# A change to a kernel

A Trainium2 kernel in raw Bass. Each change is traced through the code before it is run; then its result is given, and at the end why.

## The inputs

From the reference program:

~~~python
D_MODEL = 1024
BATCH = 1
SEQ = 256
DEPTH = 2
N_MIXERS = 2
N_A_LAYERS = (DEPTH + 1) // 2
N_B_LAYERS = DEPTH // 2
GLA_HEADS = 4
GLA_DK = (D_MODEL // 2) // GLA_HEADS
GLA_DV = D_MODEL // GLA_HEADS
GLA_GATE_RANK = 16
GLA_GATE_NORM = 16.0
GLA_CHUNK = 64
GLA_QK = GLA_HEADS * GLA_DK
GLA_V = GLA_HEADS * GLA_DV
GLA_IN = 2 * GLA_QK + 2 * GLA_V + 2 * GLA_GATE_RANK
DIFF_HEADS = 8
DIFF_DH = D_MODEL // DIFF_HEADS // 2
DIFF_QK = DIFF_HEADS * 2 * DIFF_DH
DIFF_V = DIFF_HEADS * 2 * DIFF_DH
DIFF_IN = 2 * DIFF_QK + DIFF_V
Q_BLOCK = 128
REL_BUCKETS = 32
REL_MAX_DIST = 128
D_FF = 2816
EPS = 1e-6
DEPTH_2 = 1
CTX_LEN = 256
GRID_W = 64
ATT_HEADS = 8
ATT_KV_HEADS = 2
ATT_GROUP = ATT_HEADS // ATT_KV_HEADS
ATT_HEAD_DIM = 64
WINDOW = 128
ATT_BLOCK = 128
ROPE_BASE = 10000.0
ROPE_AXIS_DIM = ATT_HEAD_DIM // 2
ML_HEADS = 4
ML_V_DIM = 128
ML_QK_DIM = 64
ML_CHUNK = 64
ML_CONV = 3
ATT_WIDTH = ATT_HEADS * ATT_HEAD_DIM
ATT_KV_WIDTH = ATT_KV_HEADS * ATT_HEAD_DIM
def setup_inputs(seed=0):
    out = dict(first_inputs(seed))
    for name, value in second_inputs(seed + 1).items():
        if name != "x":
            out[name + "_2"] = value
    return out
def setup_inputs(seed=0):
    import zlib
    import numpy as np
    out = dict(_drawn_inputs(seed))
    spreads = {}
    factors = {'gla_o_norm_g': 4.17,
     'diff_qk_norm_g': 4.176,
     'diff_subln_g': 6.499,
     'g_pre_mix_2': 5.955,
     'attn_sink_2': 8.0,
     'g_mlstm_out_2': 36.857,
     'g_post_mix_2': 18.347,
     'g_pre_ffn_2': 10.892,
     'g_post_ffn_2': 19.326}
    for name, (base, spread) in spreads.items():
        noise = np.random.default_rng([zlib.crc32(name.encode()), seed]).standard_normal(out[name].shape)
        drawn = base * np.exp(spread * noise) if base else spread * noise
        out[name] = __import__('jax').numpy.asarray(drawn.astype(out[name].dtype))
    for name, factor in factors.items():
        out[name] = (out[name] * factor).astype(out[name].dtype)
    return out
~~~

## The kernel

This version passes the check below. Parts that the changes do not touch are left out, as marked.

~~~python
from contextlib import ExitStack
import numpy as np
import concourse.bass as bass
from concourse import mybir
F32 = mybir.dt.float32
F32R = mybir.dt.float32r
U8 = mybir.dt.uint8
ALU = mybir.AluOpType
ACT = mybir.ActivationFunctionType
AX = mybir.AxisListType
P = 128
S = 256
D = 1024
KT = D // P
TT = S // P
FF = 2816
EPS = 1e-6
UC = 256
UNIT = KT * UC
RING = 3
NI = FF // UC
# ... lines 22 to 25 left out
AH, AKV, AHD, ATG = 8, 2, 64, 4
MH, MDK, MDV = 4, 64, 128
NEG = -1.0e30
COL_NORM, COL_PREMIX, COL_PREFFN, COL_C, COL_CC, COL_BG = 0, 48, 56, 64, 72, 80
# ... lines 30 to 33 left out
NORM_OF = {"ffn0": 0, "gla": 1, "ffn1": 2, "ffn2": 3, "diff": 4, "ffn3": 5, "mix": 6, "ffn4": 7}
ALL_STAGES = ("ffn0", "gla", "ffn1", "ffn2", "diff", "ffn3", "mix", "ffn4")
ADA_STAGES = ("ffn0", "ffn1", "ffn2")
ADA_WIDTH = 2 * D
def stage_units(name):
    if name in FFN_STAGES:
        return 3 * NI
    return {"gla": 17, "diff": 16, "mix": 14}[name]
def build_blocks(nc, A, C, out, stages=ALL_STAGES, scratch=None):
    with_ada = "mix" in stages
    base, n_units = {}, 0
    for name in stages:
        base[name] = n_units
        n_units += stage_units(name)
    index = {name: k for k, name in enumerate(stages)}
    index_ffn = {name: k for k, name in enumerate(n for n in stages if n in FFN_STAGES)}
# ... lines 50 to 52 left out
    with ctx:
        def sb(name, shape, dt=F32):
            return ctx.enter_context(nc.sbuf_tensor(name, shape, dt))
        sems = {}
        def sem(name):
            if name not in sems:
                sems[name] = ctx.enter_context(nc.semaphore(name))
            return sems[name]
        w_raw = sb("w_raw", [P, RING, UNIT])
        w_hi = sb("w_hi", [P, RING, UNIT], F32R)
        w_lo = sb("w_lo", [P, RING, UNIT], F32R)
        h_hi = sb("h_hi", [P, KT, 2 * S], F32R)
        h_lo = sb("h_lo", [P, KT, 2 * S], F32R)
        x_sb = sb("x_sb", [P, TT, D])
        silu_gate = sb("silu_gate", [P, 2 * S])
        act = sb("act", [P, 2 * S])
        act_hi = sb("act_hi", [P, 2, S], F32R)
        act_lo = sb("act_lo", [P, 2, S], F32R)
        ident = sb("ident", [P, P])
# ... lines 72 to 77 stand in the diff
        minus_half = sb("minus_half", [P, 64])
        level_mask = sb("level_mask", [P, 14, P], U8)
        gate_row = sb("gate_row", [P, 2, D])
        ada_col = sb("ada_col", [P, 3, 2, KT])
        st = sb("st", [P, 192])
        arena_cols = 18736
        arena = sb("arena", [P, arena_cols])
        def region(start, *shape):
            n = int(np.prod(shape))
            assert start + n <= arena_cols, (start, shape)
            view = arena[:, start:start + n]
            if len(shape) == 2:
                return view.rearrange("p (a b) -> p a b", a=shape[0])
            if len(shape) == 3:
                return view.rearrange("p (a b c) -> p a b c", a=shape[0], b=shape[1])
            if len(shape) == 4:
                return view.rearrange("p (a b c d) -> p a b c d", a=shape[0], b=shape[1], c=shape[2])
            return view
        xn = region(0, TT, D)
        acc = ctx.enter_context(nc.psum_tensor("acc", [P, TT, D], F32))
        bank = [ctx.enter_context(nc.psum_tensor(f"bank{n}", [P, 512], F32)) for n in range(4)]
        acc_bank = [acc[:, n // 2, (n % 2) * 512:(n % 2) * 512 + 512] for n in range(4)]
# ... lines 100 to 121 left out
        def next_stage(name):
            k = index[name] + 1
            return stages[k] if k < len(stages) else None
        def split_next_hi(eng, name):
            if next_stage(name):
                for n in range(2):
                    split_hi(eng, base[next_stage(name)] + n)
        def split_next_lo(eng, name):
            if next_stage(name):
                split_lo(eng, base[next_stage(name)])
        def product(pe, out_, a, b, first, last):
            pe.matmul(out_, a[0], b[0], start=first, stop=False)
            pe.matmul(out_, a[0], b[1], start=False, stop=False)
            return pe.matmul(out_, a[1], b[0], start=False, stop=last)
        def transposed_columns(pe, u, outs, tok, n_tok, h_wait=None, col0=0):
            pe.wait_ge(sem("unit_split"), u + 1)
            hi, lo = as_columns(w_hi, u), as_columns(w_lo, u)
            for ct, o in enumerate(outs):
                c = slice(col0 + ct * P, col0 + (ct + 1) * P)
                for k in range(KT):
                    if h_wait is not None and ct == 0:
# ... lines 143 to 147 left out
        def natural_columns(pe, u, outs, tok, h_wait=None, n_cols=UC):
            pe.wait_ge(sem("unit_split"), u + 1)
            hi, lo = as_columns(w_hi, u), as_columns(w_lo, u)
            for t, o in enumerate(outs):
                r = slice(tok + t * P, tok + (t + 1) * P)
                for k in range(KT):
                    if h_wait is not None and t == 0:
# ... lines 155 to 158 left out
        def add_rows(pe, u, left, first, last):
# ... lines 160 to 178 left out
        def norm_gain(name):
            i, j = {"ffn0": (0, 0), "gla": (0, 1), "ffn1": (0, 2), "ffn2": (1, 0), "diff": (1, 1),
                    "ffn3": (1, 2)}[name]
            at = COL_NORM + (i * 3 + j) * KT
            return lambda k: cols[:, at + k:at + k + 1]
        def norms_before(name):
            return sum(2 if n == "mix" else 1 for n in stages[:index[name]])
        def h_ready_before(name):
            return sum({"gla": 16, "diff": 16, "mix": 24}.get(n, 8) for n in stages[:index[name]])
        def norm_place(k):
            return bank[k // 2][:, (k % 2) * S:(k % 2 + 1) * S]
        def norm_vector(dve, n, h0, tok, g, mod=None, x=None, c0=0, unit=None):
            for t in range(TT):
                if t == 1 and unit is not None:
# ... lines 193 to 200 left out
            for k in range(KT):
                flat = norm_place(k)
                if mod is None:
# ... lines 204 to 208 left out
                else:
                    if k % 2 == 0:
                        dve.wait_ge(sem("norm_transposed"), 4 * n + k // 2 + 1)
                    dve.tensor_scalar(h_full[:, k, :], flat, mod[:, 0, k:k + 1], mod[:, 1, k:k + 1], ALU.mult,
                                      ALU.add).then_inc(sem("h_full_ready"), 1)
                    if k >= 2:
                        low(k - 2)
            if mod is not None:
                low(KT - 2)
                low(KT - 1)
        def norm_squares(eng, x, name=None, c0=0):
            for t in range(TT):
                if name is not None:
# ... lines 222 to 224 left out
        def norm_scalar(eng, n, h0, tok, g, mod=None):
            m = mods_before(n)
            for k in range(KT):
                if mod is None:
# ... lines 229 to 236 left out
        def norm_pool(pool, n, c0=0):
            for t in range(TT):
                c, done = slice(c0 + t, c0 + t + 1), 2 * n + t + 1
                pool.wait_ge(sem("norm_squares"), done)
                pool.tensor_scalar(mean_sq[:, c], ssq[:, c], 1.0 / D, EPS, ALU.mult, ALU.add)\
# ... lines 242 to 245 left out
        def keep_warm(pe, count):
            for _ in range(count):
                pe.matmul(bank[3][:, 0:P], ident[:, :], ident[:, :], start=True, stop=True)
        def norm_tensor(pe, n):
            for t in range(TT):
                pe.wait_ge(sem("norm_scaled"), 2 * n + t + 1)
                for k in range(KT):
                    last = pe.transpose(norm_place(k)[:, t * P:(t + 1) * P], xn[:, t, k * P:(k + 1) * P],
                                        ident[:, :])
# ... lines 255 to 257 left out
        def mods_before(n):
            return max(0, n - norms_before("mix")) if with_ada else 0
# ... lines 260 to 267 left out
            d = wd.rearrange("(n k p) c -> p n k c", p=P, k=2)
            return v, d
        def ada_block(name, i):
# ... lines 271 to 278 stand in the diff
                return base[name] + n_stage_units(name) - 1
            step = i + 1 if what == "down" else i
            if step == 0:
# ... lines 282 to 284 left out
        def act_apart(name, i):
            return i == NI - 1 and name != "ffn3"
# ... lines 287 to 290 left out
        def ffn_sync(sp, name):
# ... lines 292 to 296 left out
            for i in range(1, NI):
                gate_up(i)
                load_unit(sp, ffn_unit(name, i - 1, "down"), wd[:, i - 1, :, :])
                if ada_block(name, i) is not None:
                    ada_load(sp, name, ada_block(name, i), i - 1)
            load_unit(sp, ffn_unit(name, NI - 1, "down"), wd[:, NI - 1, :, :])
        def ffn_scalar(eng, name):
            steps = index_ffn[name] * NI
            stage_norm_scalar(eng, name)
            for i in range(NI):
# ... lines 307 to 310 left out
                if i < NI - 1:
# ... lines 312 to 315 left out
                eng.wait_ge(sem("act_ready"), i + steps + 1)
                if i >= 1 and not act_apart(name, i):
                    eng.wait_ge(sem("unit_used"), ffn_unit(name, i - 1, "down") + 1)
# ... lines 319 to 325 stand in the diff
                        eng.wait_ge(sem("mix_loaded"), 16 * MIX_LOADS)
                        norm_squares(eng, mix_ctx, None, 2)
                    elif i in (5, 6):
# ... lines 329 to 332 left out
        def ffn_vector(eng, name):
            steps = index_ffn[name] * NI
            stage_norm_vector(eng, name)
            for i in range(NI):
                split_lo(eng, ffn_unit(name, i + 1, "gate") if i < NI - 1 else ffn_unit(name, i, "down"))
# ... lines 338 to 342 left out
                if i < NI - 1:
                    split_lo(eng, ffn_unit(name, i + 1, "up"))
                eng.wait_ge(sem("act_hi_ready"), i + steps + 1)
                hi, lo = act_pair(name, i)
                eng.tensor_tensor(lo, act_tiles, hi.bitcast(F32), ALU.subtract).then_inc(sem("act_lo_ready"), 1)
                if i < NI - 1:
# ... lines 349 to 362 stand in the diff
            else:
                residual_vector(eng, name, 0.5)
        def residual_vector(eng, name, scale):
            k = index[name]
            for t in range(TT):
                for half in range(2):
# ... lines 369 to 373 left out
                    ins = eng.scalar_tensor_tensor(x_sb[:, t, c], acc[:, t, c], scale, x_sb[:, t, c], ALU.mult,
                                                   ALU.add)
                    if (t, half) == (0, 0):
                        ins.then_inc(sem("x_quarter"), 1)
                ins.then_inc(sem("x_updated"), 1)
        def ffn_tensor(pe, name):
            steps = index_ffn[name] * NI
# ... lines 381 to 387 left out
            for i in range(NI):
# ... lines 389 to 391 left out
                    .then_inc(sem("unit_used"), 1)
                if i:
                    pe.wait_ge(sem("act_ready"), steps + i)
# ... lines 395 to 409 stand in the diff
        GLA_COL = [2 * GLA_QK + 2 * GH * GDV + 2 * GRANK - P, 0, UC, GLA_QK, GLA_QK + UC]
        GLA_COL += [2 * GLA_QK + GH * GDV + n * UC for n in range(4)] + [2 * GLA_QK + n * UC for n in range(4)]
        N_GLA_IN = len(GLA_COL)
# ... lines 413 to 444 left out
        def gla_scalar(eng, name):
            u = base[name]
            stage_norm_scalar(eng, name)
            def unit(n):
# ... lines 449 to 454 left out
                elif n < 5:
# ... lines 456 to 466 left out
            for z in range(8):
                if z % 2 == 0:
                    eng.wait_ge(sem("gla_logits"), z // 2 + 1)
                eng.activation(gla_abs[:, z // 4, (z % 4) * S:(z % 4 + 1) * S],
                               acc_bank[z // 2][:, (z % 2) * S:(z % 2 + 1) * S], ACT.Abs,
                               bias=cols[:, COL_BG + z:COL_BG + z + 1]).then_inc(sem("gla_abs"), 1)
# ... lines 473 to 476 left out
            for d in range(2):
                eng.wait_ge(sem("gla_exp"), d + 1)
                eng.activation(gla_abs[:, d, :], gla_abs[:, d, :], ACT.Ln, bias=1.0).then_inc(sem("gla_softplus"), 1)
# ... lines 480 to 500 left out
        def gla_vector(eng, name):
# ... lines 502 to 521 left out
            for d in range(2):
# ... lines 523 to 528 left out
                for kind in range(2):
                    eng.tensor_tensor_scan(gla_b[:, d, kind, :], gla_reset[:, kind, :], gla_la[:, d, :], 0.0,
                                           ALU.mult, ALU.add).then_inc(sem("gla_sums"), 1)
# ... lines 532 to 618 left out
        def mixer_index(name, n):
            counts = {"gla": 1, "diff": 2, "mix": 1, "ffn4": 1}
            return sum(counts.get(s, 0) for s in stages[:index[name]]) + n
        def mixer_rstd(pool, name, nth, squares, value, n_cols, width):
            pool.wait_ge(squares, value)
            k = mixer_index(name, nth)
            pool.tensor_scalar(mean_sq[:, 0:n_cols], ssq[:, 0:n_cols], 1.0 / width, EPS, ALU.mult, ALU.add)\
# ... lines 626 to 629 left out
        def mixers_before(name):
            return sum(n in ("gla", "diff", "mix") for n in stages[:index[name]])
        def mixer_transpose(pe, name, src, ready):
            ready()
            for b in range(4):
                for k in range(2):
                    for t in range(TT):
                        kk = 2 * b + k
                        last = pe.transpose(bank[b][:, k * S + t * P:k * S + (t + 1) * P],
                                            src[:, t, kk * P:(kk + 1) * P], ident[:, :])
                last.then_inc(sem("mixer_transposed"), 1)
        def mixer_split_scalar(eng, name, scale_of=None):
# ... lines 642 to 647 left out
        def mixer_split_vector(eng, name, scale_of=None):
# ... lines 649 to 662 left out
        def gla_tensor(pe, name):
# ... lines 664 to 666 left out
            def unit(n):
# ... lines 668 to 672 left out
                elif n < 5:
                    last = transposed_columns(pe, u + n, [b[:, 0:S], b[:, S:2 * S]], S, S)
                else:
                    last = natural_columns(pe, u + n, [b[:, 0:UC], b[:, UC:2 * UC]], S)
                last.then_inc(sem("unit_used"), 1)
            unit(0)
# ... lines 679 to 684 stand in the diff
                                 gla_w2[0:32, d, h * GDK:(h + 1) * GDK], gla_lr[0:32, :], start=True, stop=True)
                if z % 2:
                    last.then_inc(sem("gla_logits"), 1)
# ... lines 688 to 697 left out
            for s in range(GLA_STEPS):
# ... lines 699 to 707 left out
                for n, (j, i) in enumerate(pairs):
                    for h in range(GH):
                        last = pe.matmul(acc_bank[2 * (s % 2) + n][:, h * P:(h + 1) * P], w[:, h, j, :], w[:, h, i, :],
# ... lines 711 to 804 left out
        def diff_vector(eng, name):
# ... lines 806 to 839 left out
            def logits(h):
                eng.wait_ge(sem("diff_scores"), h + 1)
                for n in range(4):
                    c, t = n // 2, n % 2
                    eng.tensor_tensor_reduce(out=diff_e[:, h % 2, c, t * S:(t + 1) * S],
                                             in0=acc_bank[2 * (h % 2) + c][:, t * S:(t + 1) * S],
                                             in1=diff_bias[:, h, t, :], scale=1.0, scalar=-3.0e38, op0=ALU.add,
# ... lines 847 to 851 left out
            def combine(h):
# ... lines 853 to 866 left out
                for t in range(TT):
                    eng.wait_ge(sem("diff_e2"), 2 * h + t + 1)
                    c = slice(t * S, (t + 1) * S)
                    eng.scalar_tensor_tensor(diff_p[:, h % 2, c], diff_e[:, h % 2, 0, c], diff_inv[:, h, t:t + 1],
                                             diff_e[:, h % 2, 1, c], ALU.mult, ALU.add)\
# ... lines 872 to 885 left out
            for t in range(TT):
                eng.wait_ge(sem("diff_o_squared"), t + 1)
                eng.tensor_reduce(ssq[:, t * DH:(t + 1) * DH],
                                  diff_osq[:, t * D:(t + 1) * D].rearrange("p (g d) -> p g d", d=P), AX.X, ALU.add)\
# ... lines 890 to 899 left out
        def diff_pool(pool, name):
            stage_norm_pool(pool, name)
            k = index[name]
            for s in stages[:k]:
                if s == "gla":
                    pool.wait_ge(sem("x_updated"), 2 * index[s] + 2)
# ... lines 906 to 923 left out
        def diff_tensor(pe, name):
# ... lines 925 to 930 left out
                    .then_inc(sem("unit_used"), 1)
            for j in range(N_DIFF_IN):
                if j >= 3:
# ... lines 934 to 939 stand in the diff
                if n == 4:
                    pe.wait_ge(sem("diff_scaled_k"), 1)
                    pe.wait_ge(sem("diff_copied"), N_DIFF_IN)
                b = acc_bank[n] if n < 4 else bank[n - 4]
                for hh in range(2):
                    for t in range(TT):
                        c = hh * S + t * P
                        last = pe.transpose(b[:, c:c + P], diff_qkv[:, n, t, hh * P:(hh + 1) * P], ident[:, :])
                last.then_inc(sem("diff_transposed"), 1)
            def scores(h):
# ... lines 950 to 954 left out
                for t in range(TT):
                    for c in range(2):
                        r = slice(c * DDH, (c + 1) * DDH)
                        last = pe.matmul(acc_bank[2 * (h % 2) + c][:, t * S:(t + 1) * S],
# ... lines 959 to 962 left out
            for h in range(DH):
# ... lines 964 to 966 left out
                for k in range(TT):
                    for t in range(TT):
                        last = pe.transpose(bank[h % 2][:, k * S + t * P:k * S + (t + 1) * P],
                                            diff_p[:, h % 2, t * S + k * P:t * S + (k + 1) * P], ident[:, :])
# ... lines 971 to 985 left out
        c_silu = ssq[:, 32:32 + 2 * KT]
        rows_in = region(8192, P)
# ... lines 988 to 995 stand in the diff
            n = block * KT + k
            if n >= 2:
                sp.wait_ge(sem("ada_added"), ada_added_before((n - 2) // KT, (n - 2) % KT + 1))
            if k == 0 and index[name] > 0:
                sp.wait_ge(sem("x_updated"), 2 * index[name])
            c = block * ADA_WIDTH
            sp.dma_start(ada_raw[:, n % 2, :], A["w_ada_2"][0, k * P:(k + 1) * P, c:c + ADA_WIDTH])\
                .then_inc(sem(f"ada_landed{n % 2}"), 16)
        def ada_added_before(block, k):
            return sum(KT * ada_sides(b) for b in range(block)) + k * ada_sides(block)
        def ada_add_vector(eng, block, k):
            n = block * KT + k
            eng.wait_ge(sem(f"ada_landed{n % 2}"), 16 * (n // 2 + 1))
# ... lines 1009 to 1015 stand in the diff
                c = c_silu[:, who * KT + k:who * KT + k + 1]
                if k == 0:
                    eng.tensor_scalar(ada_acc[:, who, :], ada_raw[:, n % 2, :], c, None, ALU.mult)\
                        .then_inc(sem("ada_added"), 1)
# ... lines 1020 to 1047 stand in the diff
                                             cols[:, COL_PREMIX:COL_PREMIX + KT], ALU.add, ALU.mult)\
                        .then_inc(sem("ada_columns"), 1)
            elif block == 1:
                eng.tensor_tensor(gate_col[:, 0, :], first, bias[0], ALU.add).then_inc(sem("ada_columns"), 1)
                eng.tensor_tensor(ada_col[:, 2, 1, :], second, bias[1], ALU.add).then_inc(sem("ada_columns"), 1)
            else:
                eng.tensor_tensor(ada_col[:, 2, 0, :], first, bias[0], ALU.add).then_inc(sem("ada_columns"), 1)
                eng.tensor_tensor(gate_col[:, 1, :], second, bias[1], ALU.add).then_inc(sem("ada_columns"), 1)
                eng.wait_ge(sem("ada_columns"), 10)
                eng.scalar_tensor_tensor(ada_col[:, 2, 0, :], ada_col[:, 2, 0, :], 1.0,
                                         cols[:, COL_PREFFN:COL_PREFFN + KT], ALU.add, ALU.mult)\
                    .then_inc(sem("ada_columns"), 1)
# ... lines 1060 to 1071 stand in the diff
                if n == 1:
                    pe.wait_ge(sem("gates_ready"), 2)
                for half in range(2):
                    rhs = gate_diag[:, n, 4 * half:4 * half + 4, :].rearrange("p k c -> p (k c)")
                    pe.matmul(bank[2 + half][:, :], ones[:, :], rhs, start=True, stop=True)\
                        .then_inc(sem("gate_rows"), 1)
        def gate_rows_scalar(eng):
            for n in range(4):
                eng.wait_ge(sem("gate_rows"), n + 1)
                eng.activation(gate_row[:, n // 2, (n % 2) * 512:(n % 2 + 1) * 512], bank[2 + n % 2][:, :], ACT.Copy)\
                    .then_inc(sem("gates_ready"), 1)
# ... lines 1083 to 1125 left out
        def chained(eng, name, ins):
            chain_count[name] = chain_count.get(name, 0) + 1
            ins.then_inc(sem("chain_" + name), 1)
# ... lines 1129 to 1133 left out
        def copied(what):
            return MIX_COPIES.index(what) + 1
# ... lines 1136 to 1140 left out
            wo = A["w_out_2"][0].rearrange("(n k p) c -> p n k c", p=P, k=2)
            for n in range(4):
                load_unit(sp, u + N_MIX_IN + n, wo[:, n])
# ... lines 1144 to 1151 stand in the diff
                (bands[:, 2 * S:3 * S], C["causal"][:, 1, 1, S:2 * S]),
                (bands[:, 3 * S:3 * S + P], C["causal"][:, 1, 0, 3 * P:4 * P]),
                (att_rope[:, :, :, :].rearrange("p a t c -> p (a t) c"), C["rope"].rearrange("p a t c -> p (a t) c")),
# ... lines 1155 to 1157 left out
            for d in range(2):
                for kind in range(2):
                    at = 8 * d + 4 * kind
                    loads.append((ml_gate_bias[4 * d:4 * d + 4, kind:kind + 1],
                                  A["b_gates_2"][:, at:at + 4].rearrange("l g -> g l")))
# ... lines 1163 to 1165 left out
            for at in (0, S + 1):
                pool.memset(ml_pad[:, :, :, at:at + 1], 0.0).then_inc(sem("ml_padded"), 1)
            norm_pool(pool, norms_before("mix"), 2)
        def ctx_place(k):
            return bank[2 + (k % 4) // 2][:, (k % 2) * S:(k % 2 + 1) * S]
        def ctx_scale_vector(eng):
            n = norms_before("mix")
# ... lines 1173 to 1176 left out
        def ctx_half_tensor(pe, half):
            n = norms_before("mix")
            pe.wait_ge(sem("norm_scaled"), 2 * n + 2)
            if half:
                pe.wait_ge(sem("h_ready"), h_ready_before("mix") + 4)
            for k in range(4 * half, 4 * half + 4):
                for t in range(TT):
                    last = pe.transpose(ctx_place(k)[:, t * P:(t + 1) * P], xn[:, t, k * P:(k + 1) * P], ident[:, :])
                if k % 2:
                    last.then_inc(sem("norm_transposed"), 1)
        def ctx_half_scalar(eng, half):
            m, h0 = mods_before(norms_before("mix")), h_ready_before("mix")
# ... lines 1189 to 1191 left out
        def ctx_half_vector(eng, half):
            n, h0, mod = norms_before("mix"), h_ready_before("mix"), ada_col[:, 1]
# ... lines 1194 to 1197 left out
            for k in range(4 * half, 4 * half + 4):
                if k % 2 == 0:
                    eng.wait_ge(sem("norm_transposed"), 4 * n + k // 2 + 1)
                eng.tensor_scalar(h_full[:, k, :], ctx_place(k), mod[:, 0, k:k + 1], mod[:, 1, k:k + 1], ALU.mult,
                                  ALU.add).then_inc(sem("h_full_ready"), 1)
# ... lines 1203 to 1206 left out
        def mix_pool(pool, name):
# ... lines 1208 to 1211 left out
            for what, wait in (("k", copied("kv")), ("q", copied("q1"))):
                pool.wait_ge(sem("mix_copied"), wait)
                for t in range(TT):
# ... lines 1215 to 1222 left out
                    for f in range(2):
                        ins = pool.tensor_tensor(t4[:, :, :, f, :], v4[:, :, :, 1 - f, :],
                                                 s4[:, :, f, :].unsqueeze(1).broadcast_to([P, nh, 2, 16]), ALU.mult)
                    chained(pool, "rope", ins)
# ... lines 1227 to 1229 left out
                    pool.tensor_tensor(v, v, tmp, ALU.add).then_inc(sem("roped"), 1)
            for h in range(MH):
                c = slice(2 * h, 2 * h + 2)
                pool.wait_ge(sem("ml_sums"), 2 * h + 2)
                pool.tensor_scalar(mean_sq[:, c], ssq[:, c], 1.0 / MDV, EPS, ALU.mult, ALU.add)\
# ... lines 1235 to 1242 left out
        def mix_scalar(eng, name):
# ... lines 1244 to 1271 left out
            eng.activation(ml_t[0:8, :], ml_t[0:8, :], ACT.Ln, bias=1.0).then_inc(sem("ml_softplus"), 1)
# ... lines 1273 to 1282 left out
            eng.activation(att_kt[:, :], acc_bank[2], ACT.Copy).then_inc(sem("att_k_ready"), 1)
# ... lines 1284 to 1323 left out
            def weights(h):
                eng.wait_ge(sem("ml_max_ready"), h + 1)
                for n in range(4):
                    w = ml_w[h % 3][:, n // 2, n % 2, :]
                    eng.activation(w, w, ACT.Exp, bias=ml_neg[:, 4 * h + n:4 * h + n + 1]).then_inc(sem("ml_exps"), 1)
# ... lines 1329 to 1384 left out
        def post_scalar(eng, name):
            for t in range(TT):
                if t == 0:
                    eng.wait_ge(sem("quarter_summed"), 3 * index[name] + 2)
# ... lines 1389 to 1392 left out
        def post_vector(eng, name, which, nth):
            k = posts_before(name)
            eng.wait_ge(sem("mixer_rstd"), mixer_index(name, nth))
            eng.wait_ge(sem("gates_ready"), 4)
# ... lines 1397 to 1403 left out
        def mix_vector(eng, name):
# ... lines 1405 to 1417 left out
            eng.tensor_scalar(ml_f[g8, 0:S], ml_f[g8, 0:S], total_ctx, None, ALU.add).then_inc(sem("ml_sums_ready"), 1)
# ... lines 1419 to 1425 left out
            def convolve(n, o, src):
                for tap in range(3):
# ... lines 1428 to 1432 left out
                    else:
                        eng.scalar_tensor_tensor(o, src(tap), w, o, ALU.mult, ALU.add).then_inc(sem("ml_convolved"), 1)
# ... lines 1435 to 1473 left out
            def decays(h):
# ... lines 1475 to 1491 left out
                for d in range(2):
                    e = slice(4 * h + 2 * d, 4 * h + 2 * d + 2)
                    ins = eng.tensor_tensor(ml_floor[:, e], ml_neg[:, e], ml_fcol[:, d, :, 4 * d + h], ALU.subtract)
                ins.then_inc(sem("ml_max_ready"), 1)
            def scores(h):
# ... lines 1497 to 1510 left out
                for t in range(TT):
                    w = ml_w[h % 3][:, 1, t, :]
                    ins = eng.tensor_scalar(w, w, ml_inv[:, 4 * h + 2 + t:4 * h + 3 + t], None, ALU.mult)
                chained(eng, "ml", ins)
                for t in range(TT):
                    eng.scalar_tensor_tensor(ml_w[h % 3][:, 0, t, :], ml_w[h % 3][:, 0, t, :],
                                             ml_inv[:, 4 * h + t:4 * h + t + 1], ml_w[h % 3][:, 1, t, :], ALU.mult,
                                             ALU.add).then_inc(sem("ml_combined"), 1)
# ... lines 1519 to 1580 left out
        def mix_tensor(pe, name):
# ... lines 1582 to 1586 left out
            pe.wait_ge(sem("x_quarter"), index[name])
            natural_columns(pe, u + MIX_KV, two(acc_bank[0]), 0).then_inc(sem("mix_kv_ctx"), 1)
            norm_tensor(pe, stage_norm(name)[0])
            natural_columns(pe, u + MIX_KV, two(acc_bank[1]), S, h_wait=h0 + KT).then_inc(sem("unit_used"), 1)
            transposed_columns(pe, u + MIX_GATES, [acc_bank[2]], 0, 2 * S).then_inc(sem("unit_used"), 1)
            natural_columns(pe, u + MIX_Q, two(acc_bank[3]), S).then_inc(sem("unit_used"), 1)
# ... lines 1593 to 1600 left out
            for d, rows in enumerate((ml_ff, ml_f)):
                for t in range(TT):
                    at = (2 * d + t) * 8
# ... lines 1604 to 1606 left out
            transposed_columns(pe, u + MIX_MQ, two(acc_bank[1]), S, S).then_inc(sem("unit_used"), 1)
# ... lines 1608 to 1636 left out
            def att_values(h):
# ... lines 1638 to 1642 left out
                for t in range(TT):
                    at = (h % 4) * TT * AHD + t * AHD
# ... lines 1645 to 1783 left out
            eng.dma_start(dst, src).then_inc(sem("small_loaded"), 16)
        def start_sync(sp):
            sp.dma_start(x_sb[:, :, :], A["x"].rearrange("b (t p) d -> p (b t) d", p=P)).then_inc(sem("x_loaded"), 16)
            sp.dma_start(ident[:, :], C["ident"]).then_inc(sem("ident_loaded"), 16)
        def start_scalar(eng):
            for src, at in row_vectors():
                eng.dma_start(rows_in[at:at + src.shape[0], :], src).then_inc(sem("rows_loaded"), 16)
            for j, at in ((0, COL_QG), (1, COL_KG)):
                for c in range(2):
                    eng.dma_start(rows_in[at:at + 1, c * DDH:(c + 1) * DDH], A["diff_qk_norm_g"][0, j:j + 1, :])\
                        .then_inc(sem("rows_loaded"), 16)
            if with_ada:
                eng.dma_start(ada_rows_in[0:48, :], A["b_ada_2"].rearrange("l (k p) -> (l k) p", p=P))\
                    .then_inc(sem("rows_loaded"), 16)
        def start_loads(pool):
            if "diff" in stages:
                pool.dma_start(bucket_in[0:32, :], C["bucket"]).then_inc(sem("bucket_loaded"), 16)
                pool.dma_start(table_in[0:32, :], A["rel_bias_table"]).then_inc(sem("bucket_loaded"), 16)
            if "gla" in stages:
# ... lines 1803 to 1807 left out
        def store_strips(pool):
            if "diff" in stages:
# ... lines 1810 to 1813 left out
        def condition_scalar(eng):
            if with_ada:
                eng.activation(c_silu, cols[:, COL_C:COL_C + 2 * KT], ACT.Silu).then_inc(sem("c_silu_ready"), 1)
        def start_vector(eng):
            eng.memset(minus_half[:, :], -0.5).then_inc(sem("half_set"), 1)
            if "gla" in stages:
                eng.memset(gla_w2[0:32, :, :], 0.0).then_inc(sem("w2_cleared"), 1)
            eng.memset(ones[:, :], 1.0).then_inc(sem("ones_set"), 1)
            eng.wait_ge(sem("rows_transposed"), 1)
            if with_ada:
                eng.tensor_copy(ada_bias[:, :], acc_bank[3][:, P:P + 48])
            eng.tensor_copy(cols[:, :], acc_bank[3][:, 0:NCOLS]).then_inc(sem("cols_ready"), 1)
        def condition_vector(eng):
            if "diff" in stages:
                eng.wait_ge(sem("strips_made"), 1)
                eng.tensor_copy(strip_out[0:DH, :], acc_bank[2][0:DH, :]).then_inc(sem("strips_copied"), 1)
        def start_tensor(pe):
            pe.wait_ge(sem("ident_loaded"), 16)
            pe.wait_ge(sem("rows_loaded"), 16 * ROW_LOADS)
            if with_ada:
                pe.transpose(acc_bank[3][:, P:P + 48], ada_rows_in[0:48, :], ident[0:48, 0:48])
            pe.transpose(acc_bank[3][:, 0:NCOLS], rows_in[0:NCOLS, :], ident[0:NCOLS, 0:NCOLS])\
                .then_inc(sem("rows_transposed"), 1)
        def strips_tensor(pe):
            if "diff" in stages:
                pe.wait_ge(sem("bucket_loaded"), 32)
                pe.matmul(acc_bank[2][0:DH, :], table_in[0:32, :], bucket_in[0:32, :], start=True, stop=True)\
                    .then_inc(sem("strips_made"), 1)
        def ffn_pool(pool, name):
            stage_norm_pool(pool, name)
            if index[name] == 0:
                store_strips(pool)
            if index[name] == 0 and "gla" in stages:
                pool.wait_ge(sem("small_loaded"), small_value())
                pool.tensor_copy(level_mask[:, :, :], mask_in[:, :, :]).then_inc(sem("masks_ready"), 1)
            if next_stage(name) == "mix":
# ... lines 1850 to 1860 left out
        STAGE_SYNC["mix"], STAGE_SCALAR["mix"], STAGE_VECTOR["mix"] = mix_sync, mix_scalar, mix_vector
        STAGE_POOL["mix"], STAGE_TENSOR["mix"] = mix_pool, mix_tensor
        MODULATED = {"mix": 0, "ffn4": 2}
        def stage_norm(name):
            n, h0 = norms_before(name), h_ready_before(name)
            if name == "mix":
                n, h0 = n + 1, h0 + KT
            if name in MODULATED:
                return n, h0, S, None, ada_col[:, MODULATED[name]]
# ... lines 1870 to 1875 stand in the diff
            norm_squares(eng, x_sb, name)
            if index[name] == 0:
                eng.wait_ge(sem("cols_ready"), 1)
            norm_scalar(eng, *stage_norm(name))
# ... lines 1880 to 1886 stand in the diff
                strips_tensor(pe)
        def stage_norm_pool(pool, name):
            if index[name] == 0:
# ... lines 1890 to 1892 left out
            if index[name] == 0:
                start_loads(pool)
        block = ctx.enter_context(nc.Block())
        @block.sync
        def _(sp):
            start_sync(sp)
            for name in stages:
                STAGE_SYNC[name](sp, name)
            sp.wait_ge(sem("x_updated"), 2 * len(stages))
# ... lines 1902 to 1904 left out
                sp.wait_ge(sem("small_loaded"), small_value())
        @block.scalar
        def _(eng):
# ... lines 1908 to 1910 left out
            for name in stages:
                STAGE_SCALAR[name](eng, name)
        @block.vector
        def _(eng):
            start_vector(eng)
            split_lo(eng, 0)
            for name in stages:
                STAGE_VECTOR[name](eng, name)
        @block.gpsimd
        def _(pool):
            for name in stages:
                STAGE_POOL[name](pool, name)
        @block.tensor
        def _(pe):
            start_tensor(pe)
            for name in stages:
# ... lines 1927 to 1932 left out
def constants():
    c = {"ident": np.eye(P, dtype=np.float32)}
# ... lines 1935 to 1951 left out
    both = np.concatenate([np.zeros((S, S)), window], 1).astype(np.float32)
# ... lines 1953 to 1995 left out
~~~

## The check

Each version is built for the chip and then run in the instruction-level simulator with its race detector on. The run must end, and the outputs must be finite and agree with the reference within bounds. A version can fail by a data race, a semaphore race, a deadlock, NaN or inf, wrong values, a read of memory that it has not written, or a refusal by the build. The simulator fills memory that was never written with NaN and refuses most reads of bytes that still belong to an earlier tile.

## Change 1, to the kernel above

~~~diff
--- before.py
+++ after.py
@@ -72,6 +72,7 @@
         cols = sb("cols", [P, NCOLS])
         ada_bias = sb("ada_bias", [P, 6 * KT])
         gate_col = sb("gate_col", [P, 2, KT])
+        ones = sb("ones", [P, P])
         ssq = sb("ssq", [P, 64])
         mean_sq = sb("mean_sq", [P, 64])
         rstd = sb("rstd", [P, 64])
@@ -271,8 +272,6 @@
             if with_ada and name in ADA_STAGES and 1 <= i <= KT:
                 return ADA_STAGES.index(name)
             return None
-        def ada_last(name, i):
-            return with_ada and name in ADA_STAGES and i == KT + 1
         def ffn_unit(name, i, what):
             u = base[name] + 2
             if what == "down" and i == NI - 1:
@@ -319,7 +318,7 @@
                 eng.activation(act_pair(name, i)[0], act_tiles, ACT.Copy).then_inc(sem("act_hi_ready"), 1)
                 if i < NI - 1:
                     split_hi(eng, ffn_unit(name, i, "down"))
-                if ada_last(name, i - 1) and name == ADA_STAGES[-1]:
+                if with_ada and next_stage(name) == "mix" and i == 9:
                     gate_rows_scalar(eng)
                 if next_stage(name) == "mix":
                     if i == 3:
@@ -349,14 +348,17 @@
                     split_lo(eng, ffn_unit(name, i, "down"))
                 if ada_block(name, i) is not None:
                     ada_add_vector(eng, ada_block(name, i), i - 1)
-                if ada_last(name, i):
-                    ada_columns_vector(eng, name)
+                if with_ada and name == ADA_STAGES[0] and i == NI - 1:
+                    eng.wait_ge(sem("ada_summed"), 1)
+                    ada_shift_scale(eng, 1)
                 if next_stage(name) == "mix":
                     if i == 4:
                         ctx_scale_vector(eng)
                     elif i in (5, 6):
                         eng.wait_ge(sem("ada_columns"), 12)
                         ctx_half_vector(eng, i - 5)
+                    elif i == 8:
+                        gate_diagonals_vector(eng)
             split_next_lo(eng, name)
             if name == "ffn4":
                 post_vector(eng, name, 1, 1)
@@ -395,15 +397,17 @@
                 transposed_columns(pe, ffn_unit(name, i, "up"), two(UP), S, S).then_inc(sem("unit_used"), 1)
                 if i:
                     pe.wait_ge(sem("act_lo_ready"), steps + i)
+                    if i == 1:
+                        ada_taken(pe, name)
                     add_rows(pe, ffn_unit(name, i - 1, "down"), hidden_tiles(i - 1), i == 1, False)
-                if ada_last(name, i):
-                    ada_sum_tensor(pe, name)
-                if ada_last(name, i - 1) and name == ADA_STAGES[-1]:
+                if with_ada and name == ADA_STAGES[0] and i == KT + 2:
+                    ada_sum_tensor(pe, 0, 1)
+                if with_ada and next_stage(name) == "mix" and i == 9:
                     gate_rows_tensor(pe)
                 if next_stage(name) == "mix" and i in (5, 6):
                     ctx_half_tensor(pe, i - 5)
             pe.wait_ge(sem("act_lo_ready"), steps + NI)
-            if with_ada and name == ADA_STAGES[-1]:
+            if next_stage(name) == "mix":
                 pe.wait_ge(sem("gates_ready"), 4)
             add_rows(pe, ffn_unit(name, NI - 1, "down"), hidden_tiles(NI - 1), False, True)
         GLA_QK = GH * GDK
@@ -679,6 +683,7 @@
             unit(1)
             pe.wait_ge(sem("gla_copied"), 1)
             pe.wait_ge(sem("small_loaded"), small_value())
+            ada_taken(pe, name)
             for z in range(8):
                 d, h = z // 4, z % 4
                 last = pe.matmul(acc_bank[z // 2][:, (z % 2) * S:(z % 2 + 1) * S],
@@ -934,6 +939,7 @@
                     pe.wait_ge(sem("diff_copied"), j - 2)
                 unit(j, None if j else h0)
             pe.wait_ge(sem("h_ready"), h0 + KT)
+            ada_taken(pe, name)
             for n in range(8):
                 if n == 0:
                     pe.wait_ge(sem("diff_scaled_q"), 1)
@@ -988,8 +994,7 @@
         ada_rows_in = region(8192 + P, P)
         ada_raw = region(4096, 2, ADA_WIDTH)
         ada_acc = region(8192 + 2 * P, 2, ADA_WIDTH)
-        gate_diag = region(4096, 2, KT, P)
-        ones = region(18608, P)
+        gate_diag = region(8192 + 2 * P, 2, KT, P)
         def ada_sides(block):
             return 2 if block == 0 else 1
         def ada_load(sp, name, block, k):
@@ -1009,7 +1014,7 @@
             if n == 0:
                 eng.wait_ge(sem("c_silu_ready"), 1)
             if k == 0 and block > 0:
-                eng.wait_ge(sem("ada_summed"), block)
+                eng.wait_ge(sem("ada_columns"), 6 if block == 1 else 8)
             if k > 0:
                 eng.wait_ge(sem("ada_added"), ada_added_before(block, k))
             for who in range(ada_sides(block)):
@@ -1020,28 +1025,31 @@
                 else:
                     eng.scalar_tensor_tensor(ada_acc[:, who, :], ada_raw[:, n % 2, :], c, ada_acc[:, who, :], ALU.mult,
                                              ALU.add).then_inc(sem("ada_added"), 1)
-        def ada_sum_tensor(pe, name):
-            block = ADA_STAGES.index(name)
+        def ada_place(who):
+            return acc_bank[0] if who == 0 else bank[2][:, :]
+        def ada_sum_tensor(pe, block, who):
             pe.wait_ge(sem("ada_added"), ada_added_before(block, KT))
-            pe.wait_ge(sem("ones_set"), 1)
-            for who in range(ada_sides(block)):
-                for j in range(2 * KT):
-                    at = who * 2 * KT + j
-                    last = pe.matmul(bank[2][:, at:at + 1], ada_acc[:, who, j * P:(j + 1) * P], ones[:, 0:1],
-                                     start=True, stop=True)
+            if who == 0:
+                pe.wait_ge(sem("x_quarter"), index[ADA_STAGES[block]] + 1)
+            else:
+                pe.wait_ge(sem("ones_set"), 1)
+            for j in range(2 * KT):
+                last = pe.matmul(ada_place(who)[:, j:j + 1], ada_acc[:, who, j * P:(j + 1) * P], ones[:, 0:1],
+                                 start=True, stop=True)
             last.then_inc(sem("ada_summed"), 1)
-        def ada_columns_vector(eng, name):
-            block = ADA_STAGES.index(name)
-            eng.wait_ge(sem("ada_summed"), block + 1)
-            first, second = bank[2][:, 0:KT], bank[2][:, KT:2 * KT]
+        def ada_shift_scale(eng, who):
+            s = ada_place(who)
+            eng.tensor_tensor(ada_col[:, who, 1, :], s[:, 0:KT], ada_bias[:, 0:KT], ALU.add)\
+                .then_inc(sem("ada_columns"), 1)
+            eng.tensor_tensor(ada_col[:, who, 0, :], s[:, KT:2 * KT], ada_bias[:, KT:2 * KT], ALU.add)\
+                .then_inc(sem("ada_columns"), 1)
+        def ada_columns_vector(eng, block):
+            eng.wait_ge(sem("ada_summed"), block + 2)
+            s = acc_bank[0]
+            first, second = s[:, 0:KT], s[:, KT:2 * KT]
             bias = [ada_bias[:, (2 * block + j) * KT:(2 * block + j + 1) * KT] for j in range(2)]
             if block == 0:
-                for who in range(2):
-                    s = bank[2][:, who * 2 * KT:(who + 1) * 2 * KT]
-                    eng.tensor_tensor(ada_col[:, who, 1, :], s[:, 0:KT], bias[0], ALU.add)\
-                        .then_inc(sem("ada_columns"), 1)
-                    eng.tensor_tensor(ada_col[:, who, 0, :], s[:, KT:2 * KT], bias[1], ALU.add)\
-                        .then_inc(sem("ada_columns"), 1)
+                ada_shift_scale(eng, 0)
                 eng.wait_ge(sem("ada_columns"), 4)
                 for who in range(2):
                     eng.scalar_tensor_tensor(ada_col[:, who, 0, :], ada_col[:, who, 0, :], 1.0,
@@ -1060,12 +1068,21 @@
                 both = gate_col[:, :, :].rearrange("p a k -> p (a k)")
                 eng.tensor_tensor(both, both, cols[:, COL_POST:COL_POST + 2 * KT], ALU.mult)\
                     .then_inc(sem("ada_columns"), 1)
-                eng.wait_ge(sem("ada_columns"), 12)
-                for n in range(2):
-                    for k in range(KT):
-                        ins = eng.tensor_scalar(gate_diag[:, n, k, :], ident[:, :], gate_col[:, n, k:k + 1], None,
-                                                ALU.mult)
-                    ins.then_inc(sem("gate_diagonals"), 1)
+        def ada_taken(pe, name):
+            if ada_block_before(name) is not None:
+                pe.wait_ge(sem("ada_columns"), (4, 8, 10)[ada_block_before(name)])
+        def gate_diagonals_vector(eng):
+            eng.wait_ge(sem("ada_columns"), 12)
+            for n in range(2):
+                for k in range(KT):
+                    ins = eng.tensor_scalar(gate_diag[:, n, k, :], ident[:, :], gate_col[:, n, k:k + 1], None,
+                                            ALU.mult)
+                ins.then_inc(sem("gate_diagonals"), 1)
+        def ada_block_before(name):
+            k = index[name]
+            if with_ada and k > 0 and stages[k - 1] in ADA_STAGES:
+                return ADA_STAGES.index(stages[k - 1])
+            return None
         def gate_rows_tensor(pe):
             for n in range(2):
                 pe.wait_ge(sem("gate_diagonals"), n + 1)
@@ -1144,8 +1161,6 @@
         def mix_loads(pool, before):
             if index[before] > 0:
                 pool.wait_ge(sem("x_updated"), 2 * index[before])
-            pool.wait_ge(sem("gates_ready"), 4)
-            pool.wait_ge(sem("ada_columns"), 12)
             loads = [
                 (mix_ctx[:, :, :], A["ctx_2"].rearrange("b (t p) d -> p (b t) d", p=P)),
                 (bands[:, 0:2 * S], C["causal"][:, 0, 1, :]),
@@ -1870,6 +1885,8 @@
             return n, h0, S, norm_gain(name), None
         def stage_norm_vector(eng, name):
             norm_vector(eng, *stage_norm(name), x=x_sb, unit=base[name] + 1)
+            if ada_block_before(name) is not None:
+                ada_columns_vector(eng, ada_block_before(name))
             if index[name] == 0:
                 condition_vector(eng)
         def stage_norm_scalar(eng, name):
@@ -1880,7 +1897,9 @@
             if index[name] == 0:
                 condition_scalar(eng)
         def stage_norm_tensor(pe, name):
-            if index[name] > 0:
+            if ada_block_before(name) is not None:
+                ada_sum_tensor(pe, ada_block_before(name), 0)
+            elif index[name] > 0:
                 keep_warm(pe, 16)
             norm_tensor(pe, stage_norm(name)[0])
             if index[name] == 0:
~~~

### Trace

**Step 1. Hunks in order.**
- `ones` leaves arena 18608 and becomes its own [P, P] buffer.
- `ada_last` goes.
- Scalar: `gate_rows_scalar` moves from ffn2 step 10 to ffn3 `i == 9`.
- Vector: `ada_columns_vector` leaves the steps; ffn0 step 10 gains `ada_shift_scale(eng, 1)`; ffn3 step 8 gains the diagonals.
- PE: `ada_taken` before the first `acc` write; who=1 sum at ffn0 step 10; gate rows at ffn3 step 9; the `gates_ready` 4 wait moves to ffn3.
- gla and diff PE: `ada_taken` added.
- `gate_diag` moves from 4096 to 8448, over `ada_acc[:, 0]`.
- `ada_add_vector` waits on `ada_columns` 6 or 8.
- Sums go to `acc_bank[0]` (who 0) or `bank[2]` (who 1).
- `mix_loads` drops two waits.
- Stage norms: vector gains the columns; PE gains the sum and loses `keep_warm` there.

**Step 2. Space.** Bytes per partition: `w_raw`, `w_hi`, `w_lo` 3 x 24576 = 73728; `h_hi`, `h_lo` 32768, giving 106496; `x_sb` 8192, giving 114688; `silu_gate`, `act`, `act_hi`, `act_lo` 8192, giving 122880; `ident` 512; `cols` at most 512, since its transpose comes from at most 128 rows; `ada_bias` 192; `gate_col` 64; `ones` 512; four [P, 64] buffers 1024; `level_mask` 1792; `gate_row` 8192; `ada_col` 192; `st` 768; arena 74944. The sum is 211584. The Trainium skill's SBUF page gives about 208 KiB usable. It fits by about 1,200 bytes, if the unprinted lines allocate nothing further.

**Step 3. Do the `ada_summed` values fit?** Each `ada_sum_tensor` call gives one increment, on its last matmul. ffn0 step 10 gives 1, gla norm 2, ffn2 norm 3, diff norm 4. Vector waits for 1 in ffn0, then `block + 2` = 2, 3, 4. All increments come from PE in order, so the counts match.

**Step 4. `ada_columns`.** ffn0 step 10: 1, 2. gla: 3, 4, a wait for 4, then two premix operations: 6. ffn2: 7, 8. diff: 9, 10, a wait for 10, then 11 and 12. `ada_add_vector` waits for 6 before block 1 and 8 before block 2; both are reached earlier on the vector queue. `ada_taken` waits for 4, 8, 10, which are exactly the completions of the reads of `acc_bank[0]`. `gate_diagonals_vector` waits for 12. All increments come from one engine, so no other increment can meet a wait.

**Step 5. May PE write `acc_bank[0]` at the start of a stage?** It waits for `x_quarter` at 1, 3 or 4. `residual_vector` increments on (t, half) = (0, 0), the reader of that bank. Vector then reads the other three banks, so no bank is shared. Stage indices 0, 2, 3 plus one agree with one increment per stage. `mix_tensor` also waits for `x_quarter` at index 6.

**Step 6. Can a later PE write cut off the vector read?** ffn2: the first `add_rows` is at `i == 1`, directly after `ada_taken` (8). gla: the logits matmuls follow `ada_taken` (4). diff: the transposes follow it (10). Would diff's `unit(j)` use `acc_bank` before that? The transposes wait for all `diff_copied` only at `n == 4`, where they enter `bank`. That points to the units using `bank`. Their destination line is left out.

**Step 7. `bank[2]` in ffn0.** PE writes columns 0..15 at step 10 after `ada_added` 16 and `ones_set`; vector waits for `ada_summed` 1 and reads. The next PE use is the gla norm, after `norm_scaled`, and PE has already passed `x_quarter` 1, incremented by a vector instruction after that read. VectorE is strict FIFO with a pipe flush between instructions; the kernel's `x_updated` on the second half relies on the same completion order. Were `bank[2]` used by the ffn gate or up tiles, the old sum at step 9 would have shared it too. The two tile names are not printed beyond `UP`.

**Step 8. Operands.** `ones[:, 0:1]` is fp32 SBUF, moving; `ada_acc` slices are [128, 128] stationary. The output is [128, 1] in PSUM. Vector's additions take one PSUM tensor and one SBUF tensor. Start and stop are both set, so no bits from an earlier group matter; the accumulation group in `acc_bank[0]` was finished before `x_quarter`. In ffn2 the next `acc_bank[0]` group starts with `i == 1` as `first`.

**Step 9. `ada_acc` lives longer.** Block 0 side 0, columns 8448..10496, is now read by PE in gla's norm; block 2 is read in diff's norm. Vector and scalar writes of those stages follow PE products issued after the sum. What about DMAs from pool? `diff_pool` runs `stage_norm_pool`, then the gla `x_updated` wait, then unprinted lines that may load `diff_bias`. Nothing printed orders them after PE's sum. The start of `diff_bias` is left out, so an overlap cannot be shown. `act_pair` of the apart step 10 also has an unprinted place. Both stay open.

**Step 10. Does ffn3 deadlock?** PE at `i == 9`: gate 9, up 9, `act_lo_ready` steps+9, `add_rows` for down 8, then a wait for `gate_diagonals` 1. Vector gives that at its step 8, where `gate_diagonals_vector` itself waits only for `ada_columns` 12 from diff. PE issues two row products, then waits for `gates_ready` 2. Scalar at step 9 needs gate 9 and `unit_used` of down 8, both earlier in PE order, and `act_ready`, which vector gives after up 9; it then copies rows 1 and 2. PE continues, and rows 3 and 4 follow. Step 10 comes after on every queue. The cycle does not close.

**Step 11. Banks in ffn3.** Context halves use `bank[2]` and `bank[3]` at steps 5 and 6. PE's rows at step 9 follow vector step 8 by `gate_diagonals`, and scalar step 8 by the `act_hi_ready` to `act_lo_ready` chain. For n=1, `gates_ready` 2 covers both scalar reads. The final `gates_ready` 4 wait precedes the last `add_rows` and so all mix products.

**Step 12. The dropped `mix_loads` waits.** Keeping `gates_ready` 4 would have blocked: scalar needs `mix_loaded` at step 3, while the gates come at step 9. `ones` is out of the arena and `gate_diag` has left 4096, so the old hazards at those places are gone. `ada_columns` 12 is produced in diff's norm, while `x_updated` 10 follows all of diff. Whether `mix_ctx`, `bands`, `att_rope` or `ml_pad` cross 8448..10496 rests on unprinted offsets.

**Step 13. `gate_diag` over `ada_acc`.** The last read of `ada_acc` is block 2's sum, `ada_summed` 4, which vector awaited in diff. The diagonals come two stages later. `ones` is written before `ones_set`, which PE awaits in ffn0.

**Step 14. Weighing.** Every printed count, bank and queue order closes. The riskiest new access is PE's write of `acc_bank[0]` beside the residual, closed by the `x_quarter` wait and, for its reader, by `ada_taken`. The remaining danger is a race on arena columns 8448..10496 with a load at an unprinted offset. The forecast is a pass.

Verdict before the run: it passes the check (chance of passing: 70 in 100).

### Result

The version passed the check.

## Why change 1 passed

A near version failed with a data race:

~~~text
PsumBankConflict: PSUM bank conflict (core 0): PE WRITE(acc) and the earlier DVE READ(acc) both use PSUM bank 0, partitions 0-31, and nothing orders them: the earlier instruction is DVE instruction #105 and engine PE is only synchronized with DVE instructions through #103.
Prior Instruction I-2290 : DVE TensorTensor out=[dt.float32@ada_col_set:[[48, 128], [1, 8]]] in=[dt.float32@acc_set+8:[[2048, 128], [1, 8]], dt.float32@ada_bias_set+8:[[48, 128], [1, 8]]] op=AluOpType.add  update:S[ada_columns]++1
[cut]
~~~

From that version to this one:

~~~diff
--- before.py
+++ after.py
@@ -349,4 +349,7 @@
                 if ada_block(name, i) is not None:
                     ada_add_vector(eng, ada_block(name, i), i - 1)
+                if with_ada and name == ADA_STAGES[0] and i == NI - 1:
+                    eng.wait_ge(sem("ada_summed"), 1)
+                    ada_shift_scale(eng, 1)
                 if next_stage(name) == "mix":
                     if i == 4:
@@ -395,4 +398,6 @@
                 if i:
                     pe.wait_ge(sem("act_lo_ready"), steps + i)
+                    if i == 1:
+                        ada_taken(pe, name)
                     add_rows(pe, ffn_unit(name, i - 1, "down"), hidden_tiles(i - 1), i == 1, False)
                 if with_ada and name == ADA_STAGES[0] and i == KT + 2:
@@ -679,4 +684,5 @@
             pe.wait_ge(sem("gla_copied"), 1)
             pe.wait_ge(sem("small_loaded"), small_value())
+            ada_taken(pe, name)
             for z in range(8):
                 d, h = z // 4, z % 4
@@ -934,4 +940,5 @@
                 unit(j, None if j else h0)
             pe.wait_ge(sem("h_ready"), h0 + KT)
+            ada_taken(pe, name)
             for n in range(8):
                 if n == 0:
@@ -1031,4 +1038,10 @@
                                  start=True, stop=True)
             last.then_inc(sem("ada_summed"), 1)
+        def ada_shift_scale(eng, who):
+            s = ada_place(who)
+            eng.tensor_tensor(ada_col[:, who, 1, :], s[:, 0:KT], ada_bias[:, 0:KT], ALU.add)\
+                .then_inc(sem("ada_columns"), 1)
+            eng.tensor_tensor(ada_col[:, who, 0, :], s[:, KT:2 * KT], ada_bias[:, KT:2 * KT], ALU.add)\
+                .then_inc(sem("ada_columns"), 1)
         def ada_columns_vector(eng, block):
             eng.wait_ge(sem("ada_summed"), block + 2)
@@ -1037,10 +1050,5 @@
             bias = [ada_bias[:, (2 * block + j) * KT:(2 * block + j + 1) * KT] for j in range(2)]
             if block == 0:
-                for who in range(2):
-                    s = ada_place(who)
-                    eng.tensor_tensor(ada_col[:, who, 1, :], s[:, 0:KT], bias[0], ALU.add)\
-                        .then_inc(sem("ada_columns"), 1)
-                    eng.tensor_tensor(ada_col[:, who, 0, :], s[:, KT:2 * KT], bias[1], ALU.add)\
-                        .then_inc(sem("ada_columns"), 1)
+                ada_shift_scale(eng, 0)
                 eng.wait_ge(sem("ada_columns"), 4)
                 for who in range(2):
@@ -1061,4 +1069,7 @@
                 eng.tensor_tensor(both, both, cols[:, COL_POST:COL_POST + 2 * KT], ALU.mult)\
                     .then_inc(sem("ada_columns"), 1)
+        def ada_taken(pe, name):
+            if ada_block_before(name) is not None:
+                pe.wait_ge(sem("ada_columns"), (4, 8, 10)[ada_block_before(name)])
         def gate_diagonals_vector(eng):
             eng.wait_ge(sem("ada_columns"), 12)
~~~

The riskiest place is bank 0 of `acc`. PE writes the modulation sum there in the stage norm. Vector reads it only afterwards in `ada_columns_vector`, while PE moves on to other writes of that bank.

In gla the next printed one is the logits matmul for `z` = 0. The new `ada_taken(pe, name)` stands before it and waits for `ada_columns` 4. That value comes from the second add of `ada_shift_scale(eng, 0)`, the last reader of the bank.

The near version lacks this call. Its message names a DVE TensorTensor that reads `acc_set+8` and `ada_bias_set+8` and writes the start of `ada_col_set`: the scale add of side 0, so block 0, in gla. It is DVE instruction #105, and PE is synchronized only through #103. The PE write is likely that first logits matmul; the message does not name its line.

The message gives the rule: two engines on one PSUM bank and the same partitions need an order. The PSUM page says the same.

A second hazard: the near version read side 1 from `bank[2]` in gla's norm, after `norm_tensor` had written transposes over it. The read at ffn0's last step removes that.

On a chip. No chip run of this version is shown, and a pass in the simulator leaves that open.

The trace in hindsight. The forecast was right. Steps 4 to 6 decided it: `ada_taken` at 4, 8 and 10 matches the last reads of `acc_bank[0]`, and `x_quarter` at 1, 3 and 4 guards PE's write.

Step 13 is false in "The diagonals come two stages later": `diff` has index 4 and `ffn3` index 5, so it is one stage. The order it claims still holds.

Step 7 rested partly on the old code for the gate and up tiles, step 6 on an unprinted `unit(j)` destination, step 2 on unprinted allocations, and steps 9 and 12 on unprinted arena offsets. The pass settles these doubts for the checker.

To carry over. When a small PE result moves into a PSUM bank that the next phase also writes, check two orders: PE's write after the bank's old reader, and PE's next write after the new reader, by its own semaphore value or that of a later compute instruction (or a drain) of the same engine, in every stage that follows.
